# A change to a kernel

A Trainium2 kernel in Tile. Each change is traced through the code before it is run; then its result is given, and at the end why.

## The inputs

From the reference program:

~~~python
D_MODEL = 2048
BATCH = 1
SEQ = 256
DEPTH = 1
N_Q_HEADS = 32
N_KV_HEADS = 4
GROUP = N_Q_HEADS // N_KV_HEADS
HEAD_DIM = 64
ATTN_WIDTH = N_Q_HEADS * HEAD_DIM
KV_WIDTH = N_KV_HEADS * HEAD_DIM
WINDOW = 128
BLOCK = 128
NEG_INF = -1e30
N_BUCKETS = 32
MAX_DISTANCE = 128
LRU_WIDTH = D_MODEL
LRU_BLOCKS = 16
LRU_BLOCK_W = LRU_WIDTH // LRU_BLOCKS
CONV_WIDTH = 4
LRU_C = 8.0
D_FF = 4 * D_MODEL
EPS = 1e-6
IN_SPLITS = (LRU_WIDTH, LRU_WIDTH, ATTN_WIDTH, KV_WIDTH, KV_WIDTH, D_MODEL, D_MODEL)
IN_WIDTH = sum(IN_SPLITS)
DEPTH_2 = 2
HEAD_DIM_2 = 128
H_FOX = 6
H_DSA = 6
H_MEM = 4
D_FOX = H_FOX * HEAD_DIM_2
D_DSA = H_DSA * HEAD_DIM_2
D_MEMG = H_MEM * HEAD_DIM_2
D_MIX = D_FOX + D_DSA + D_MEMG
IDX_HEADS = 16
IDX_DIM = 64
INDEX_TOPK = 256
N_MEM = 256
Q_BLOCK = 128
ROPE_THETA = 10000.0
LN_EPS = 1e-5
ALPHA = (2 * DEPTH_2) ** 0.25
BETA = (8 * DEPTH_2) ** -0.25
NEG = -1e30
N_IN = sum(SPLITS)
_drawn_inputs = setup_inputs
def setup_inputs(seed=0):
    out = dict(first_inputs(seed))
    for name, value in second_inputs(seed + 1).items():
        if name != "x":
            out[name + "_2"] = value
    return out
def setup_inputs(seed=0):
    import zlib
    import numpy as np
    out = dict(_drawn_inputs(seed))
    spreads = {}
    factors = {'norm1_g': 8.0,
     'conv_b': 5.41,
     'lru_wa': 2.68,
     'lru_ba': 8.0,
     'lru_bx': 8.0,
     'attn_sinks': 8.0,
     'rel_bias': 3.42,
     'norm2_g': 5.761,
     'final_g': 2.689,
     'mem_2': 3.666,
     'b_forget_2': 40.752,
     'w_mem_kv_2': 3.523}
    for name, (base, spread) in spreads.items():
        noise = np.random.default_rng([zlib.crc32(name.encode()), seed]).standard_normal(out[name].shape)
        drawn = base * np.exp(spread * noise) if base else spread * noise
        out[name] = __import__('jax').numpy.asarray(drawn.astype(out[name].dtype))
    for name, factor in factors.items():
        out[name] = (out[name] * factor).astype(out[name].dtype)
    return out
~~~

## The kernel

This version passes the check below. Parts that the changes do not touch are left out, as marked.

~~~python
import math
from collections import deque
from contextlib import ExitStack
import numpy as np
import concourse.bass as bass
import concourse.tile as tile
from concourse import mybir
from concourse.masks import make_identity
F32 = mybir.dt.float32
F32R = mybir.dt.float32r
AF = mybir.ActivationFunctionType
OP = mybir.AluOpType
AX = mybir.AxisListType
P = 128
S = 256
D = 2048
KC = D // P
BIG = -1e30
LOW = -3e38
RAW = 3
HALF = 4
T4 = 5
SEGS = [(0, 8), (8, 16)]
MODE_A = 3
RATE = 0.5
PE_WAIT = 8
SKEW = 32
ALPHA = 4.0 ** 0.25
GELU = math.sqrt(2.0 / math.pi)
V_NAMES = ["norm1_g", "conv_w0", "conv_w1", "conv_w2", "conv_w3", "conv_b", "lru_ba", "lru_bx",
           "lru_lambda", "norm2_g", "final_g", "ln_gain0", "ln_gain1", "ln_bias0", "ln_bias1"]
V_AT = {n: 16 * i for i, n in enumerate(V_NAMES)}
V_BADA = 16 * len(V_NAMES)
V_W = V_BADA + 96
C_MASK, C_RC, C_RS, C_IC, C_IS, C_KS, C_DELTA = 0, 256, 512, 768, 1024, 1280, 1536
C_W = 1542
ORDER_2 = (["misc"] + [f"iq{i}" for i in range(8)] + [f"dq{i}" for i in range(6)]
           + [f"dk{i}" for i in range(6)] + [f"dv{i}" for i in range(6)]
           + [f"mq{i}" for i in range(4)] + [f"fq{i}" for i in range(6)]
           + [f"fk{i}" for i in range(6)] + [f"fv{i}" for i in range(6)]
           + [f"dg{i}" for i in range(6)] + [f"mg{i}" for i in range(4)]
           + [f"fg{i}" for i in range(6)])
BASE_2 = dict(fq=0, fk=768, fv=1536, fg=2304, f_logit=3072, dq=3078, dk=3846, dv=4614, dg=5382,
              iq=6150, ik=7174, iw=7238, mq=7254, mg=7766)
ORDER_1 = ([f"{a}{4 * g + i}" for g in range(4) for a in ("lx", "lg") for i in range(4)]
           + ["k0", "k1", "v0", "v1"] + [f"q{i}" for i in range(16)])
BASE_1 = dict(lx=0, lg=2048, q=4096, k=6144, v=6400, ga=6656, gb=8704)
class Unit:
    def __init__(self, src, rhs, evac, kc0=0, nk=KC, mode=2, load=None):
        self.rhs, self.evac, self.kc0, self.nk, self.mode = rhs, evac, kc0, nk, mode
        self.load = load or Load(src, nk)
        self.at = self.load.units * nk
        self.load.units += 1
        self.load.native = mode == 4
class Load:
    def __init__(self, src, nk):
        self.src, self.nk, self.units, self.raw, self.tag, self.done = src, nk, 0, None, "w", []
    @property
    def blocks(self):
        return self.units * self.nk
    @property
    def pieces(self):
        return 0 if self.native else (self.blocks + 7) // 8
class Job:
    def __init__(self, gen):
        self.gen, self.wants, self.over, self.after = gen, None, False, 0
    def step(self, now=0):
        try:
            self.wants = next(self.gen)
            self.after = now + PE_WAIT
        except StopIteration:
            self.over = True
class Net:
    def __init__(self, ctx, tc, t, out, taps=None):
        self.tc, self.nc, self.t, self.out, self.taps = tc, tc.nc, t, out, taps or {}
        pool = lambda name, **kw: ctx.enter_context(tc.tile_pool(name=name, bufs=1, **kw))
        self.sb = pool("sb")
        self.pp = pool("pp", space=bass.MemoryType.PSUM)
        self.dr = pool("dr", space=bass.MemoryType.DRAM)
        self.entries = []
        self.conc = 2
        self.n = 0
    def tile(self, shape, tag, bufs, dtype=F32):
        self.n += 1
        return self.sb.tile(shape, dtype, tag=tag, name=f"{tag}_{self.n}", bufs=bufs)
    def one(self, shape, name, dtype=F32):
        return self.sb.tile(shape, dtype, tag=name, name=name, bufs=1)
    def b32(self, shape, dtype=F32):
        return self.tile(shape, "b32", 3, dtype)
    def pair(self):
        return self.b32([P, KC, 2 * S], F32R)
    def b16(self, shape):
        return self.tile(shape, "b16", 2)
    def t4(self, shape):
        return self.tile(shape, "t4", T4)
    def t1(self):
        return self.tile([P, S], "t1", 6)
    def sm(self, w=16):
        return self.tile([P, 16], "sm", 8)[:, :w]
    def bank(self):
        self.n += 1
        return self.pp.tile([P, 512], F32, tag="sd", name=f"sd_{self.n}", bufs=5)
    def tt(self, out, a, b, op):
        self.nc.vector.tensor_tensor(out, a, b, op=op)
    def ts(self, out, a, s1, op0, s2=None, op1=None):
        if s2 is None:
            self.nc.vector.tensor_scalar(out, a, s1, None, op0=op0)
        else:
            self.nc.vector.tensor_scalar(out, a, s1, s2, op0=op0, op1=op1)
    def stt(self, out, a, s, b, op0, op1, accum=None):
        self.nc.vector.scalar_tensor_tensor(out, a, s, b, op0=op0, op1=op1, accum_out=accum)
    def act(self, out, a, func, **kw):
        self.nc.scalar.activation(out, a, func, **kw)
    def split(self, dst, src):
        n = dst.shape[-1] // 2
        hi = dst[..., :n]
        self.act(hi, src, AF.Copy)
        self.tt(dst[..., n:], src, hi.bitcast(F32), OP.subtract)
    def vec(self, name):
        return self.vecs[:, V_AT[name]:V_AT[name] + 16]
    def tap(self, name, ap):
        if name in self.taps:
            self.nc.sync.dma_start(self.taps[name], ap)
    def W(self, *a, **k):
        self.entries.append(("W", [Unit(*a, **k)]))
    def K(self, units):
        for u in units[1:]:
            u.load.tag = "t4"
        self.entries.append(("W", units))
    def G(self, col, early=False):
        self.entries.append(("G", (col, early)))
    def L(self, dst, src):
        self.entries.append(("L", (dst, src)))
    def X(self, fn, end=False):
        self.entries.append(("E" if end else "X", fn))
    def task(self, gen, first=False):
        self.tasks.insert(0 if first else len(self.tasks), Job(gen))
    def advance(self, pe, tasks=True):
        for job in self.evacs + (self.tasks[:self.conc] if tasks else []):
            if (job.wants == "pe") == pe and (not pe or self.now >= job.after):
                job.step(self.now)
        self.evacs = [j for j in self.evacs if not j.over]
        self.tasks = [j for j in self.tasks if not j.over]
    def flush(self):
        while self.evacs:
            for job in self.evacs:
                job.step()
            self.evacs = [j for j in self.evacs if not j.over]
    def drain(self, n=0):
        self.flush()
        while len(self.tasks) > n:
            for job in self.tasks[:self.conc]:
                job.step()
            self.tasks = [j for j in self.tasks if not j.over]
    def run(self):
        self.evacs, self.tasks, self.now = [], [], 0
        loads, conv = [], []
        for i, (kind, e) in enumerate(self.entries):
            if kind == "W":
                new = [u.load for u in e if u.at == 0]
                loads += new
                conv += [(i, x, p) for p in range(2) for x in new if p < x.pieces]
            elif kind in "GL":
                loads.append((kind, e))
                if kind == "G":
                    conv.append((i, e, 0))
        tiles = {}
        at = dict(load=0, conv=0, out=0, early=0, pieces=0)
        def load():
            while at["load"] < len(loads):
                e = loads[at["load"]]
                if isinstance(e, Load):
                    if at["out"] == RAW:
                        return
                    at["out"] += 1
                    e.raw = self.tile([P, D], "raw", RAW)
                    dst = e.raw[:, :e.blocks * P]
                    if e.units == 1:
                        self.nc.sync.dma_start(dst, e.src.rearrange("p k n -> p (k n)"))
                    else:
                        self.nc.sync.dma_start(dst.rearrange("p (u x) -> p u x", u=e.units),
                                               e.src.rearrange("u p k n -> p u (k n)"))
                elif e[0] == "L":
                    self.nc.sync.dma_start(e[1][0](), e[1][1])
                else:
                    col, early = e[1]
                    src = self.t["w_ada"][col]
                    if early:
                        if at["early"] == HALF - 1:
                            return
                        at["early"] += 1
                        pair = self.tile([P, 1024], "wh", HALF), self.tile([P, 1024], "wl", HALF)
                        for n, x in enumerate(pair):
                            self.nc.sync.dma_start(x, src[:, n * 1024:(n + 1) * 1024])
                        tiles[e[1]] = pair
                    else:
                        if at["out"] == RAW:
                            return
                        at["out"] += 1
                        tiles[e[1]] = self.tile([P, D], "raw", RAW)
                        self.nc.sync.dma_start(tiles[e[1]], src)
                at["load"] += 1
        def freed(what="out"):
            at[what] -= 1
            load()
        def product(e):
            col, early = e
            x = tiles.pop(e)
            dst = self.mod[:, col:col + 1]
            if early:
# ... lines 211 to 218 left out
        def convert(until, pieces):
            while at["conv"] < len(conv):
                i, e, p = conv[at["conv"]]
                if isinstance(e, tuple):
                    if i > until or e not in tiles:
                        return
                    at["conv"] += 1
                    product(e)
                    continue
                if e.raw is None:
                    return
                if e.tag == "w":
                    if at["pieces"] >= pieces:
                        return
                    at["pieces"] += 1
                    wh, wl = self.tile([P, 1024], "wh", HALF, F32R), self.tile([P, 1024], "wl", HALF, F32R)
                else:
                    wh, wl = (self.tile([P, 1024], "t4", T4, F32R) for _ in range(2))
                at["conv"] += 1
                src = e.raw[:, p * 1024:min(p * 1024 + 1024, e.blocks * P)]
                n = src.shape[-1]
                self.act(wh[:, :n], src, AF.Copy)
                self.tt(wl[:, :n], src, wh[:, :n].bitcast(F32), OP.subtract)
                e.done.append((wh, wl))
                if p == e.pieces - 1:
                    freed()
        load()
        order = [i for i, (kind, e) in enumerate(self.entries) if kind == "W"]
        later = dict(zip(order, order[2:] + [1 << 30] * 2))
        used, credit = 0, 0
        for i, (kind, e) in enumerate(self.entries):
            if kind in "XE":
                self.more = lambda: convert(i, used + HALF)
                if kind == "X":
                    self.more()
                else:
                    convert(i, 0)
                e()
                self.more()
            if kind != "W":
                continue
            u = e[0]
            end = u.at + u.nk
            need = 0 if u.mode == 4 else (end + 7) // 8 - u.at // 8
            own = 0 if u.mode == 4 else u.load.pieces - u.at // 8 if end == u.load.blocks else end // 8 - u.at // 8
            convert(i, used + need)
            self.advance(True)
            ps = self.mm(e)
            self.now += len(e) * e[0].nk
            for u in e:
                if u.mode == 4:
                    freed()
            nxt = next((k for k, _ in self.entries[i + 1:] if k in "WE"), "E")
            for n in range(2):
                credit += e[0].nk * len(e)
                self.advance(False, credit >= KC)
                credit -= KC * (credit >= KC)
                convert(later[i], used + HALF + ((own * (n + 1) + 1) // 2 if nxt == "W" else 0))
            used += own
            for u, p in zip(e, ps):
                parts = [p[:, :S]] + ([p[:, S:]] if u.mode == 2 else [])
                self.evacs.append(Job(u.evac(parts)))
        self.drain()
    def mm(self, units):
        mm = self.nc.tensor.matmul
        out = []
        for u in units:
            self.n += 1
            out.append(self.pp.tile([P, 512], F32, tag="mm", name=f"mm_{self.n}", bufs=3))
        for k in range(units[0].nk):
            for u, ps in zip(units, out):
                rhs = u.rhs()[:, u.kc0 + k]
                first, last = k == 0, k == u.nk - 1
                if u.mode == 4:
                    mm(ps[:, :S], u.load.raw[:, k * P:(k + 1) * P], rhs, start=first, stop=last)
                    continue
                at = u.at + k
                wh, wl = (x[:, at % 8 * P:at % 8 * P + P] for x in u.load.done[at // 8])
                if u.mode == 2:
                    mm(ps, wh, rhs, start=first, stop=False)
                else:
                    mm(ps[:, :S], wh, rhs[:, :S], start=first, stop=False)
                    mm(ps[:, :S], wh, rhs[:, S:], start=False, stop=False)
                mm(ps[:, :S], wl, rhs[:, :S], start=False, stop=last)
        return out
    def total(self, parts, out=None):
        if len(parts) == 1:
            if out is None:
                return parts[0]
            self.act(out, parts[0], AF.Copy)
            return out
        t = self.t1()
        self.act(t, parts[1], AF.Copy)
        yield
        out = t if out is None else out
        self.tt(out, t, parts[0], OP.add)
        return out
    def column_sums(self, accs):
        b = self.bank()
        last = len(accs[0]) - 1
        for n, acc in enumerate(accs):
            for qt in range(2):
                c = 2 * n + qt
                for m in range(last + 1):
                    self.nc.tensor.matmul(b[:, c:c + 1], acc[m][:, qt * P:(qt + 1) * P], self.ones[:, 0:1],
                                          start=m == 0, stop=m == last)
        return b
    def over_partitions(self, dst, col):
        for qt in range(2):
            self.nc.tensor.matmul(dst[:, qt * P:(qt + 1) * P], col[:, qt:qt + 1].to_broadcast([P, P]), self.ident,
                                  start=True, stop=True)
    def rsqrt(self, v, eps):
        w = self.sm(8)
        u, y, z = w[:, 0:2], w[:, 2:4], w[:, 4:6]
        self.ts(u, v, eps, OP.add)
        self.act(y, u, AF.Sqrt)
        self.nc.vector.reciprocal(y, y)
        self.tt(z, y, y, OP.mult)
        self.stt(z, u, -0.5, z, OP.mult, OP.mult)
        self.stt(y, z, 1.5, y, OP.add, OP.mult)
        return y
    def rms(self, acc):
        b = self.column_sums([acc])
        y = self.rsqrt(b[:, 0:2], 1e-6)
        r = self.bank()[:, :S]
        self.over_partitions(r, y)
        return r
    def warm_sqrt(self):
        self.act(self.zero2, self.zero, AF.Sqrt)
    def attend(self, seg, scores, bias, sink, values, done):
# ... lines 349 to 359 left out
        for j in range(2):
            for qt, keys, at in seg:
                c = 2 * j + qt
                if bias is None:
                    nc.vector.tensor_reduce(mx[:, c:c + 1], ss[j][:, at:at + keys], axis=AX.X, op=OP.max)
                else:
                    nc.vector.tensor_tensor_reduce(s[:, j, at:at + keys], ss[j][:, at:at + keys],
                                                   bias(j, qt, keys), 1.0, LOW, OP.add, OP.max,
                                                   mx[:, c:c + 1])
        if sink is None:
# ... lines 370 to 422 left out
    def start(self):
# ... lines 424 to 455 left out
        self.kvm = self.dr.tile([2, 2, P, 1024], F32, tag="kvm", name="kvm")
# ... lines 457 to 494 left out
    def chunks(self, first, affine, last):
        got = {}
        for n in range(KC + 2):
            if n < KC:
                got[n] = first(n)
            if n >= 1 and n - 1 < KC:
                affine(n - 1, got[n - 1])
            if n >= 2:
                last(n - 2, got.pop(n - 2))
    def small(self):
# ... lines 505 to 511 left out
        x, e, s, z, acc, l = (self.sm() for _ in range(6))
# ... lines 513 to 528 left out
        self.skew = self.dr.tile([32, SKEW, 384], F32, tag="skew", name="skew")
        nc.scalar.dma_start(self.skew, rows[:32, None, :384].to_broadcast([32, SKEW, 384]))
    def log1p(self, out, e, s, z, acc):
        self.ts(s, e, 2.0, OP.add)
        self.nc.vector.reciprocal(s, s)
        self.tt(s, s, e, OP.mult)
        self.tt(z, s, s, OP.mult)
        self.ts(acc, z, 1.0 / 15, OP.mult)
        for n in (13, 11, 9, 7, 5, 3):
            self.stt(acc, acc, 1.0 / n, z, OP.add, OP.mult)
        self.stt(acc, acc, 1.0, s, OP.add, OP.mult)
        self.ts(out, acc, 2.0, OP.mult)
    def to_rows(self, vt, dst, c):
        yield "pe"
        b = self.bank()
        for kt in range(2):
            self.nc.tensor.transpose(b[:, kt * P:(kt + 1) * P], vt[:, kt * P:(kt + 1) * P], self.ident)
        yield
        self.act(dst[:, :, c:c + P], b[:, :S].rearrange("p (a b) -> p a b", a=2), AF.Copy)
# ... lines 548 to 562 left out
    def split_begin(self):
        self.part = self.b32([P, 32, S])
    def part_unit(self, name, seg, first, last, load):
        kind, n = name[:2], int(name[2:])
        part = lambda: self.part[:, n + 16 * (kind == "lg")]
        def evac(parts):
            yield
            v = parts[0]
            if first:
                self.act(part(), v, AF.Copy)
            elif not last:
                self.tt(part(), part(), v, OP.add)
            else:
                yield from (self.lx_done if kind == "lx" else self.lg_done)(n, part(), v)
# ... lines 577 to 614 left out
    def lru_group(self, g):
# ... lines 616 to 618 left out
        w = [self.tile([P, 4, P], "lw", 1), self.scr[:, 7680:].rearrange("p (a b) -> p a b", a=4)]
# ... lines 620 to 622 left out
        for _ in range(3):
# ... lines 624 to 671 left out
    def k_unit(self, n):
        def evac(parts):
            yield
            if n == 0:
                kv = self.tile([P, 1542], "blk", 1)
                self.kd = kv[:, :1024].rearrange("p (a b) -> p a b", a=4)
                self.va = kv[:, 1024:1536].rearrange("p (a b) -> p a b", a=2)
            k = yield from self.total(parts)
            yield
            for j in range(2):
                for d in range(2):
                    self.act(self.kd[64 * d:64 * d + 64, 2 * n + j], k[64 * j:64 * j + 64], AF.Copy)
        return evac
    def v_unit(self, n):
        def evac(parts):
            yield
            v = yield from self.total(parts, self.t1())
            yield from self.to_rows(v, self.va, n * P)
        return evac
    def q_unit(self, n):
        def evac(parts):
            yield
            if n == 0:
                self.q = self.b16([P, KC, S])
                self.attp = None
                self.attended = []
            q = yield from self.total(parts)
            yield
            self.act(self.q[:, n], q, AF.Copy, scale=0.125)
            self.task(self.local_attention(n))
        return evac
# ... lines 703 to 713 left out
        def scores(j, qt, keys, out):
            r = slice(64 * j, 64 * j + 64)
            nc.tensor.matmul(out, self.q[r, n, qt * P:(qt + 1) * P], self.kd[r, g, :keys], start=True, stop=True)
        def values(j, o):
            return lambda kt: self.va[:, kt, 64 * g:64 * g + 64], o[64 * j:64 * j + 64, :S]
        def done(o):
            if self.attp is None:
                self.act(self.q[:, n], o[:, :S], AF.Copy)
                self.attended.append(n)
            else:
                self.split(self.attp[:, n], o[:, :S])
        yield from self.attend([(0, P, 0), (1, S, P)], scores, lambda j, qt, keys: bt[:, j, S - keys:],
                               (self.sinks[:, 2 * n:2 * n + 2], self.sinks[:, 32 + 2 * n:34 + 2 * n]), values, done)
    def block1(self):
        t = self.t
        mem = [(l, i) for l in range(2) for i in range(8)]
        gs = deque(x for kc in range(KC) for x in (16 + kc, kc))
        done = [0]
        def g(n, early=False):
            for _ in range(n):
                if gs:
                    self.G(gs.popleft(), early)
                    if len(gs) % 2 == 0:
                        kc = done[0]
                        done[0] += 1
                        self.X(lambda kc=kc: self.task(self.h_chunk(kc)))
# ... lines 740 to 752 left out
        def whole(name):
            self.W(t["w_in"][ORDER_1.index(name)], lambda: self.h, unit[name[0]](int(name[1:])), mode=3)
        rest = deque(range(32, 96))
        owed = [0.0]
        def some(rate):
            owed[0] += rate
            while owed[0] >= 1 and rest:
                owed[0] -= 1
                self.G(rest.popleft())
# ... lines 762 to 780 left out
        def ga_evac(n):
            def evac(parts):
                yield
                th = yield from self.total(parts)
                yield
                self.act(self.part[:, 16 + n], th, AF.Tanh, scale=0.5)
            return evac
        def ya_evac(n):
            def evac(parts):
                yield
                v = yield from self.total(parts)
                yield
                ya = self.part[:, 16 + n]
                self.stt(ya, ya, 1.0, v, OP.add, OP.mult)
            return evac
        def gb_evac(n):
            def evac(parts):
                yield
                th = yield from self.total(parts)
                yield
                self.act(self.part[:, n], th, AF.Tanh, scale=0.5)
            return evac
        def yb_evac(n):
            def evac(parts):
                yield
                if n == 0:
                    self.mg = self.pair()
                v = yield from self.total(parts)
                m = self.t1()
                self.stt(m, self.part[:, n], 1.0, v, OP.add, OP.mult)
                self.tt(m, m, self.part[:, 16 + n], OP.add)
                yield
                self.act(self.mg[:, n, :S], m, AF.Copy)
                yield
                self.tt(self.mg[:, n, S:], m, self.mg[:, n, :S].bitcast(F32), OP.subtract)
            return evac
        def wo_evac(n):
            def evac(parts):
                yield
                if n == 14:
                    self.warm_sqrt()
                x = self.x[:, n]
                for p in parts:
                    self.stt(x, p, self.gate1[:, n:n + 1], x, OP.mult, OP.add)
                yield from self.squares(n)
            return evac
# ... lines 827 to 829 left out
        def lru_ready():
            self.flush()
            self.lru_over = getattr(self, "lru_over", False)
            self.tap("h", self.h[:, :, :S].bitcast(F32))
            while not self.lru_over:
                for job in self.tasks[:self.conc]:
                    job.step()
                self.tasks = [j for j in self.tasks if not j.over]
# ... lines 838 to 841 left out
        def att_pair():
            self.tap("rec", self.rec[:, :, :S].bitcast(F32))
            self.attp = self.pair()
            done = list(self.attended)
            def convert():
                for n in done:
                    self.split(self.attp[:, n], self.q[:, n])
                    yield
            self.task(convert())
# ... lines 851 to 855 left out
        def att_ready():
            self.drain()
            self.x = self.b16([P, KC, S])
            self.nc.scalar.dma_start(self.x, t["xT"])
# ... lines 860 to 863 left out
        def merged_ready():
            self.flush()
            self.tap("att", self.attp[:, :, :S].bitcast(F32))
            self.tap("merged", self.mg[:, :, :S].bitcast(F32))
            self.tap("mod0", self.mod[:, :48])
            self.gate1 = self.one([P, 16], "gate1")
            self.tt(self.gate1, self.mod[:, 32:48], self.vecs[:, V_BADA + 32:V_BADA + 48], OP.add)
            self.ts(self.gate1, self.gate1, 0.5, OP.mult)
# ... lines 872 to 884 left out
            def first(kc):
                v = self.t1()
                self.tt(v, self.x[:, kc], r, OP.mult)
                return v
            def affine(kc, v):
                if kc % 3 == 2:
                    self.ts(v, v, a[:, kc:kc + 1], OP.mult, m[:, 48 + kc:49 + kc], OP.add)
                else:
                    self.act(v, v, AF.Identity, scale=a[:, kc:kc + 1], bias=m[:, 48 + kc:49 + kc])
                self.act(self.h[:, kc, :S], v, AF.Copy)
            def last(kc, v):
                self.tt(self.h[:, kc, S:], v, self.h[:, kc, :S].bitcast(F32), OP.subtract)
# ... lines 897 to 933 left out
        def ff1(c):
            units = [(t["w_ff1"][16 * c + n], h, f1_evac(c, n)) for n in range(16)]
            if c == 0:
                self.K([Unit(*u) for u in units[:2]])
                units = units[2:]
            for u in units:
                some(0.55)
                self.W(*u)
        def ff2(c):
            for n in range(16):
                self.W(t["w_ff2"][c, n], lambda: hid[c], f2_evac(c, n))
        def gate2():
            self.load_cons()
            self.gate2 = self.one([P, 16], "gate2")
            self.tt(self.gate2, self.mod[:, 80:96], self.vecs[:, V_BADA + 80:V_BADA + 96], OP.add)
            self.xs = self.b16([P, KC, S])
        ff1(0)
        ff1(1)
        while rest:
            self.G(rest.popleft())
        self.X(gate2)
        ff2(0)
# ... lines 956 to 961 left out
    def squares(self, n):
        x = self.x[:, n]
        if n == 0:
            self.act(self.r1, x, AF.Square)
            return
        q = self.t1()
        self.act(q, x, AF.Square)
        if n == 15:
            self.sq = q
            return
        yield
        self.tt(self.r1, self.r1, q, OP.add)
    def rope(self, out, v, c, s, scale=None):
        w = self.t1()
        k = {} if scale is None else dict(scale=scale)
        self.act(w[:64], v[64:], AF.Copy, **k)
        self.act(w[64:], v[:64], AF.Copy, **k)
        if scale is None:
            self.tt(out, v, c, OP.mult)
        else:
            self.stt(out, v, scale, c, OP.mult, OP.mult)
        yield
        self.tt(w, w, s, OP.mult)
        self.tt(out, out, w, OP.add)
    def load_cons(self):
        cons = self.tile([P, 1542], "blk", 1)
        self.nc.scalar.dma_start(cons, self.t["cons"])
        at = lambda c, n=S: cons[:, c:c + n]
        self.mask, self.rc, self.rs, self.ic, self.isn = (at(c) for c in (C_MASK, C_RC, C_RS, C_IC, C_IS))
        self.ks, self.delta = at(C_KS), at(C_DELTA, 6)
    def layer(self, l):
        nc, t = self.nc, self.t
        L = {}
        def begin():
            if l == 0:
# ... lines 997 to 1001 left out
                def residual():
                    for n in range(0, 16, 4):
                        yield
                        for m in range(n, n + 4):
                            self.tt(self.x[:, m], self.x[:, m], self.r1, OP.mult)
                    self.tap("xb2", self.x)
                self.task(residual())
            a, b, w = self.b32([P, 8192]), self.b32([P, 8192]), self.b16([P, 4096])
            rows = lambda x, at, n: x[:, at * S:(at + n) * S].rearrange("p (a b) -> p a b", a=n)
            L.update(dq=rows(a, 0, 6), dk=rows(a, 6, 6), kmem=rows(a, 12, 4), iq=rows(a, 16, 8),
                     fq=rows(a, 16, 6), fk=rows(a, 22, 6), mq=rows(a, 28, 4))
            two = lambda at, n: b[:, at:at + 2 * n].rearrange("p (a b) -> p a b", a=2)
            L.update(dv=two(0, 768), fv=two(1536, 768), vmem=two(3072, 512), y=rows(b, 16, 16))
            L.update(kpad=w[:, 0:512].rearrange("p (a b) -> p a b", a=2), sc=w[:, 512:896], sel=w[:, 896:1280],
                     wi=w[:, 1280:1312], cl=w[:, 1536:1792], cr=w[:, 1792:2048],
                     rel=[w[:, 2048:2560], w[:, 2560:3072]], csh=w[:, 3072:3328], s12=w[:, 3328:3840],
                     s4=w[:, 3840:4096])
            nc.scalar.dma_start(L["kmem"], self.kvm[l, 0].rearrange("p (a b) -> p a b", a=4))
            nc.scalar.dma_start(L["vmem"], self.kvm[l, 1].rearrange("p (a b) -> p a b", a=2))
# ... lines 1021 to 1025 left out
        def whole(parts, out=None, scale=None):
            if l == 0:
                v = yield from self.total(parts, self.t1())
                out = v if out is None else out
                if scale is None:
                    self.tt(out, v, self.r1, OP.mult)
                else:
                    self.stt(out, v, scale, self.r1, OP.mult, OP.mult)
                return out
            if scale is None:
                return (yield from self.total(parts, self.t1() if out is None else out))
            v = yield from self.total(parts)
            self.ts(out, v, scale, OP.mult)
            return out
        def misc_evac(parts):
            yield
            v = yield from whole(parts)
            k, w = self.t1(), self.t1()
            yield
            self.act(w[0:32], v[32:64], AF.Copy)
            self.act(w[32:64], v[0:32], AF.Copy)
            u, z = self.t1(), self.t1()
            self.act(u[0:16], v[96:112], AF.Copy, scale=0.25)
            self.act(z[0:6], v[64:70], AF.Copy)
            self.tt(k[:64], v[:64], self.ic[:64], OP.mult)
            yield
            self.tt(w[:64], w[:64], self.ks[:64], OP.mult)
            self.tt(k[:64], k[:64], w[:64], OP.add)
            self.ts(z[0:6], z[0:6], self.bfor[:, l:l + 1], OP.add)
            self.task(forget(z))
            yield "pe"
            b = self.bank()
            for qt in range(2):
                nc.tensor.transpose(b[:, 16 * qt:16 * qt + 16], u[0:16, qt * P:(qt + 1) * P], self.ident[:16, :16])
            yield
            for d in range(2):
                self.act(L["kpad"][32 * d:32 * d + 32, d], k[0:32], AF.Copy)
                self.act(L["kpad"][64 + 32 * d:96 + 32 * d, d], k[32:64], AF.Copy)
            nc.vector.tensor_copy(L["wi"], b[:, :32])
        def forget(z):
            e, r, q, acc = (self.t1()[:6] for _ in range(4))
            z = z[:6]
            yield
            self.stt(e, z, -1.0, z, OP.mult, OP.max)
            yield
            self.act(e, e, AF.Exp, scale=-1.0)
            yield
            self.log1p(r, e, r, q, acc)
            self.stt(z, z, 0.0, r, OP.min, OP.subtract)
            nc.gpsimd.memset(q, 1.0)
            yield
            nc.vector.tensor_tensor_scan(L["cl"][0:6], q, z, 0.0, OP.mult, OP.add)
            yield
            self.act(L["cr"][32:38], L["cl"][0:6], AF.Copy, scale=-1.0)
        def index():
            for i in range(8):
                yield "pe"
                bs = []
                for qt in range(2):
                    keys = (qt + 1) * P
                    b = self.bank()
                    o = b[:, :2 * keys].rearrange("p (a b) -> p a b", a=2)
                    nc.tensor.matmul(o, L["iq"][:, i, qt * P:(qt + 1) * P], L["kpad"][:, :, :keys],
                                     start=True, stop=True)
                    bs.append(b)
                yield
                for qt in range(2):
                    keys = (qt + 1) * P
                    self.act(L["rel"][qt][:, :2 * keys], bs[qt][:, :2 * keys], AF.Relu, scale=0.125)
                yield
                for qt in range(2):
                    keys, at = (qt + 1) * P, qt * P
                    for d in range(2):
                        w = L["wi"][:, 16 * qt + 2 * i + d:16 * qt + 2 * i + d + 1]
                        base = self.mask[:, S - keys:] if i == 0 and d == 0 else L["sc"][:, at:at + keys]
                        self.stt(L["sc"][:, at:at + keys], L["rel"][qt][:, d * keys:(d + 1) * keys], w, base,
                                 OP.mult, OP.add)
            for r in range(8):
                for at, keys in ((0, P), (P, S)):
                    m = self.sm(8)
                    nc.vector.max(m, L["sc"][:, at:at + keys])
                    nc.vector.match_replace(L["sc"][:, at:at + keys], m, L["sc"][:, at:at + keys], LOW)
                yield
            self.ts(L["sel"], L["sc"], LOW, OP.is_equal, 1.0, OP.subtract)
            for at, keys in ((0, P), (P, S)):
                self.stt(L["sel"][:, at:at + keys], L["sel"][:, at:at + keys], -BIG, self.mask[:, S - keys:],
# ... lines 1112 to 1114 left out
        def heads(q, k, v, h, y):
            def scores(j, qt, keys, out):
                nc.tensor.matmul(out, L[q][:, h + j, qt * P:(qt + 1) * P], L[k][:, h + j, :keys],
                                 start=True, stop=True)
            def values(j, o):
                return lambda kt: L[v][:, kt, (h + j) * P:(h + j + 1) * P], o[:, j * S:(j + 1) * S]
            def done(o):
                self.act(L["y"][:, y + h:y + h + 2], o.rearrange("p (a b) -> p a b", a=2), AF.Copy)
            return scores, values, done
        def dsa(h):
            scores, values, done = heads("dq", "dk", "dv", h, 6)
            while "indexed" not in L:
                yield
            yield from self.attend(causal, scores, lambda j, qt, keys: L["sel"][:, qt * P:qt * P + keys],
                                   None, values, done)
        def mem(h):
            scores, values, done = heads("mq", "kmem", "vmem", h, 12)
            yield from self.attend([(0, S, 0), (1, S, S)], scores, None, None, values, done)
        def fox(h):
            _, values, done = heads("fq", "fk", "fv", h, 0)
            rh = []
            for j in range(2):
                r = self.t1()
                self.ts(r, L["cr"], self.delta[:, h + j:h + j + 1], OP.mult)
                rh.append(r)
            def scores(j, qt, keys, out):
                nc.tensor.matmul(out, L["fq"][:, h + j, qt * P:(qt + 1) * P], L["fk"][:, h + j, :keys],
                                 start=True, stop=False)
                nc.tensor.matmul(out, L["cl"][:, qt * P:(qt + 1) * P], rh[j][:, :keys], start=False, stop=True)
            yield from self.attend(causal, scores, lambda j, qt, keys: self.mask[:, S - keys:], None, values, done)
        scale = P ** -0.5
        def evac(kind, n):
            def iq(parts):
                yield
                v = yield from whole(parts)
                yield
                yield from self.rope(L["iq"][:, n], v, self.ic, self.isn)
                if n == 7:
                    self.task(index())
            def dq(parts):
                yield
                v = yield from whole(parts)
                yield
                yield from self.rope(L["dq"][:, n], v, self.rc, self.rs, scale)
            def dk(parts):
                yield
                v = yield from whole(parts)
                yield
                yield from self.rope(L["dk"][:, n], v, self.rc, self.rs)
            def v(parts):
                yield
                x = yield from whole(parts)
                yield from self.to_rows(x, L[kind], n * P)
                if n == 5:
                    for h in (0, 2, 4):
                        self.task((dsa if kind == "dv" else fox)(h))
            def fk(parts):
                yield
                yield from whole(parts, L["fk"][:, n])
            def q(parts):
                yield
                yield from whole(parts, L[kind][:, n], scale)
                if kind == "mq" and n == 3:
                    self.task(mem(0))
                    self.task(mem(2))
            def gate(parts):
                yield
                at = n + dict(fg=0, dg=6, mg=12)[kind]
                g = yield from whole(parts)
                th = self.t1()
                yield
                self.act(th, g, AF.Tanh, scale=0.5)
                yield
                y = L["y"][:, at]
                self.stt(g, th, 1.0, g, OP.add, OP.mult)
                self.stt(y, g, 0.5, y, OP.mult, OP.mult)
                if kind == "fg":
                    yield
                    self.split(L["yp"][:, at], y)
            return dict(misc=misc_evac, iq=iq, dq=dq, dk=dk, dv=v, fv=v, fk=fk, fq=q, mq=q, dg=gate, mg=gate,
                        fg=gate)[kind]
        def pairs():
            for n in range(6, 16):
                self.split(L["yp"][:, n], L["y"][:, n])
                yield
        def before_fg():
            self.drain()
            L["yp"] = self.pair()
            self.task(pairs())
        units = []
        for i, name in enumerate(ORDER_2):
            kind = name.rstrip("0123456789")
            unit = (t["w_in_2"][l, i], lambda: self.xp, evac(kind, int(name[len(kind):] or 0)))
            if name == "fg0":
                self.X(before_fg)
            elif name in ("dq0", "fq0", "dg0"):
                self.X(self.flush)
            if l == 1 and i < 2:
                units.append(Unit(*unit))
                if i == 1:
                    self.K(units)
            else:
                self.W(*unit)
        def after():
            self.drain()
            self.tap(f"ycat{l}", L["y"])
        def sums(n):
            d = self.x[:, n]
            if n == 15:
                self.sq = self.t1()
                self.act(self.sq, d, AF.Square)
            elif n:
                self.tt(L["s12"][:, :S], L["s12"][:, :S], d, OP.add)
                q = self.t1()
                self.act(q, d, AF.Square)
                yield
                self.tt(L["s12"][:, S:], L["s12"][:, S:], q, OP.add)
            else:
                self.act(L["s12"][:, :S], d, AF.Copy)
                self.act(L["s12"][:, S:], d, AF.Square)
        def first_sums():
            s4, x = L["s4"], self.x
            self.tt(s4, x[:, 0], x[:, 1], OP.add)
            self.tt(s4, s4, x[:, 2], OP.add)
            self.tt(s4, s4, x[:, 3], OP.add)
            yield "pe"
            b = self.bank()
            nc.tensor.matmul(b[:, :S], self.ones, s4, start=True, stop=True)
            yield
            self.act(L["csh"], b[:, :S], AF.Copy, scale=4.0)
            for n in range(4):
                yield
                self.tt(x[:, n], x[:, n], L["csh"], OP.subtract)
                yield from sums(n)
        def o_evac(n):
            def evac(parts):
# ... lines 1251 to 1260 left out
                if n > 3:
                    while "shift" not in L:
                        yield
                    self.tt(z, z, L["csh"], OP.subtract)
                    yield
                    yield from sums(n)
# ... lines 1267 to 1270 left out
        def norm():
            self.flush()
            s1, s2 = L["s12"][:, :S], L["s12"][:, S:]
            b = self.column_sums([[s1, self.x[:, 15]], [s2, self.sq]])
            w = self.sm()
# ... lines 1276 to 1288 left out
            def first(n):
                u = self.t1()
                self.tt(u, x[:, n], mr[:, :S], OP.subtract)
                self.tt(u, u, mr[:, S:], OP.mult)
                return u
            def affine(n, u):
                self.act(self.x[:, n], u, AF.Identity, scale=gain[:, n:n + 1], bias=bias[:, n:n + 1])
                if l == 0:
                    self.act(self.xp[:, n, :S], self.x[:, n], AF.Copy)
                elif n % 4 == 3:
                    nc.sync.dma_start(self.out.rearrange("(k p) t -> p k t", p=P)[:, n - 3:n + 1],
                                      self.x[:, n - 3:n + 1])
            def last(n, u):
                if l == 0:
                    self.tt(self.xp[:, n, S:], self.x[:, n], self.xp[:, n, :S].bitcast(F32), OP.subtract)
# ... lines 1304 to 1306 left out
def body(tc, t, out, taps=None, blocks=2):
    with ExitStack() as ctx:
        net = Net(ctx, tc, t, out, taps)
        ctx.enter_context(tc.manual_schedule())
        net.start()
        net.block1()
        if blocks > 1:
            for l in range(2):
                net.layer(l)
        net.run()
def tiled(w):
    k, n = w.shape
    return np.ascontiguousarray(w.reshape(k // P, P, n // P, P).transpose(2, 1, 0, 3))
def feat(x):
    return np.ascontiguousarray(x.T.reshape(KC, P, S).transpose(1, 0, 2))
# ... lines 1322 to 1326 left out
    def table(half):
        f = (np.float32(10000.0) ** (-np.arange(half, dtype=np.float32) / np.float32(half))).astype(np.float32)
        a = pos[:, None] * f[None, :]
        return np.cos(a).T.astype(np.float32), np.sin(a).T.astype(np.float32)
# ... lines 1331 to 1340 left out
def buckets():
    rel = 255 - np.arange(384)
    ok = (rel >= 0) & (rel < 128)
    r = np.clip(rel, 0, 127)
    large = 16 + (np.log(np.maximum(r, 1).astype(np.float32) / np.float32(16)) / np.float32(math.log(8.0))
                  * np.float32(16)).astype(np.int32)
    b = np.where(r < 16, r, np.minimum(large, 31))
    hot = np.zeros((32, 768), np.float32)
    hot[b[ok], np.arange(384)[ok]] = 1.0
    hot[:, 384:] = np.where(ok, 0.0, BIG)
    return hot
# ... lines 1352 to 1354 left out
        kind = name.rstrip("0123456789")
# ... lines 1356 to 1393 left out
def kernel(**inputs):
    import concourse.bacc as bacc
    from concourse.bass_utils import run_bass_kernel_spmd
    nc = bacc.Bacc("TRN2", target_bir_lowering=False, num_devices=1, dynamic_dma_scratch_size=1024)
    arrays = {f"in_{k}": v for k, v in layout(inputs).items()}
    t = {k[3:]: nc.dram_tensor(k, v.shape, F32, kind="ExternalInput").ap() for k, v in arrays.items()}
    out = nc.dram_tensor("out", (D, S), F32, kind="ExternalOutput").ap()
    with tile.TileContext(nc) as tc:
        body(tc, t, out)
    r = run_bass_kernel_spmd(nc, [arrays], core_ids=[0])
    return np.ascontiguousarray(r.results[0]["out"].T)[None]
~~~

## The check

Each version is built for the chip and then run in the instruction-level simulator with its race detector on. The run must end, and the outputs must be finite and agree with the reference within bounds. A version can fail by a data race, a semaphore race, a deadlock, NaN or inf, wrong values, a read of memory that it has not written, or a refusal by the build. The simulator fills memory that was never written with NaN and refuses most reads of bytes that still belong to an earlier tile. Tile gives a tile its slot at its first write; tiles of one tag take their slots in the order in which the code first writes them, while other ready work may be reordered; a deadlock over slots is found when the kernel is built. The race detector takes semaphore waits and drains, with what follows from them, as order. Queue order serves between TensorE's matmuls and transposes, except in the row-tile case below; on another engine it does not order a compute instruction's write after an earlier compute instruction's read, whatever the distance. It also counts as data races, when nothing orders them, two engines on one PSUM bank and 32-partition quadrant, reads included; two matmuls from different row tiles of one tiling mode into one bank and quadrant; and two Pool instructions in which different Q7 cores both read or both write the same 16 partitions, the cores being counted from each operand's start partition. A wait on an engine's compute instruction covers its earlier compute instructions. Most reads of SBUF or PSUM bytes last written under another tensor's name are refused, padding included.

## Change 1, to the kernel above

~~~diff
--- before.py
+++ after.py
@@ -136,7 +136,7 @@
     def task(self, gen, first=False):
         self.tasks.insert(0 if first else len(self.tasks), Job(gen))
     def advance(self, pe, tasks=True):
-        for job in self.evacs + (self.tasks[:self.conc] if tasks else []):
+        for job in self.evacs[::-1] + (self.tasks[:self.conc] if tasks else []):
             if (job.wants == "pe") == pe and (not pe or self.now >= job.after):
                 job.step(self.now)
         self.evacs = [j for j in self.evacs if not j.over]
@@ -164,7 +164,7 @@
                 loads.append((kind, e))
                 if kind == "G":
                     conv.append((i, e, 0))
-        tiles = {}
+        tiles, pending = {}, deque()
         at = dict(load=0, conv=0, out=0, early=0, pieces=0)
         def load():
             while at["load"] < len(loads):
@@ -238,8 +238,12 @@
                 src = e.raw[:, p * 1024:min(p * 1024 + 1024, e.blocks * P)]
                 n = src.shape[-1]
                 self.act(wh[:, :n], src, AF.Copy)
-                self.tt(wl[:, :n], src, wh[:, :n].bitcast(F32), OP.subtract)
                 e.done.append((wh, wl))
+                pending.append((e, p, src, wh[:, :n], wl[:, :n]))
+        def settle(n=0):
+            while len(pending) > n:
+                e, p, src, wh, wl = pending.popleft()
+                self.tt(wl, src, wh.bitcast(F32), OP.subtract)
                 if p == e.pieces - 1:
                     freed()
         load()
@@ -248,13 +252,17 @@
         used, credit = 0, 0
         for i, (kind, e) in enumerate(self.entries):
             if kind in "XE":
-                self.more = lambda: convert(i, used + HALF)
+                def more():
+                    settle()
+                    convert(i, used + HALF)
+                    settle()
+                self.more = more
                 if kind == "X":
-                    self.more()
+                    more()
                 else:
                     convert(i, 0)
                 e()
-                self.more()
+                more()
             if kind != "W":
                 continue
             u = e[0]
@@ -262,6 +270,7 @@
             need = 0 if u.mode == 4 else (end + 7) // 8 - u.at // 8
             own = 0 if u.mode == 4 else u.load.pieces - u.at // 8 if end == u.load.blocks else end // 8 - u.at // 8
             convert(i, used + need)
+            settle(max(0, at["pieces"] - used - need))
             self.advance(True)
             ps = self.mm(e)
             self.now += len(e) * e[0].nk
@@ -273,6 +282,7 @@
                 credit += e[0].nk * len(e)
                 self.advance(False, credit >= KC)
                 credit -= KC * (credit >= KC)
+                settle()
                 convert(later[i], used + HALF + ((own * (n + 1) + 1) // 2 if nxt == "W" else 0))
             used += own
             for u, p in zip(e, ps):
~~~

### Trace

1. Hunks in order.
 - `advance`: `self.evacs[::-1]` steps the newest evacuation job first. It touches emission order on ACT and DVE, and first-write order in tags such as `t1` (6 slots).
 - `pending` is a new deque.
 - `convert`: the DVE subtract into `wl` and the `freed()` call move into `settle(n)`, which leaves the `n` newest. Tags `wh`/`wl` (HALF=4), `t4` (5) and `raw` (3) are involved.
 - X/E entries: `more` is settle, convert, settle.
 - Before `mm`: `settle(max(0, at["pieces"] - used - need))`.
 - Between `advance(False)` and the look-ahead `convert`: `settle()`.

2. Is every `wl` written before the matmul that reads it? `at["pieces"]` counts only tag `w`. Suppose used=10, need=2 and pieces=14: 2 stay pending, pieces 12 and 13, while 10 and 11 are settled. For a `K` pair, conversion order is w0, t4_0, w1, t4_1, because `conv` runs p outside x. Anything converted beyond the needed pieces is newer, and there are at least `n` such items (t4 pieces only add to them). The `n` left are therefore never needed ones. At pieces = used+need, n=0 and all are settled. That closes the read.

3. Can delayed `freed()` starve `convert` so that `u.load.done` is short? The in-loop `settle()` runs just before look-ahead `convert`, so every finished raw is released first and up to three are loaded. If a load held a single nk=8 unit, one piece, the look-ahead would reach 3 instead of 4 before `e.raw is None` returns. The next unit needs 1. For 16-block loads, 2 loads give 4 pieces and the next unit needs 2. X entries settle on both sides. No shortage appears in these cases.

4. Does a deferred `wl` ask for a slot held by a later matmul? The look-ahead bound is `used + HALF + own`, which after `used += own` is at most 4 beyond the consumed pieces. Each `wl` written before the matmul has a slot that is unused or released by work already emitted. The raw tile also lives until its subtract, but `at["out"]` is decremented only there, so the count stays within 3. The mode 4 raws were already released out of order with converted ones. No cycle here.

5. The reversed `advance` comes next. A plain W job is appended at the end of its entry, takes steps 1 and 2 during the next W, and 3 and 4 during the one after. Does an `n == 0` allocation (`self.q`, `kv`, `self.mg`) now come after its user? The n=0 job reaches step 2 before job 1 is appended, so these close. `self.K` appends two jobs at once. For `f1_evac` the deciding lines are left out and are not guessed at. The other pair is misc with iq0 in layer l=1.

6. Layer l=1, `t1` tiles by step, all mode 2, so `total` has a yield.
 - misc: step 1 nothing. Step 2 writes t_m. Step 3 writes v_m, the last read of t_m, and calls `k, w = self.t1(), self.t1()` without a write. Step 4 writes w_m, u, z, then `self.tt(k[:64], v[:64], self.ic[:64], OP.mult)`, which is the first write of k and the last read of v_m.
 - iq: step 2 writes t_i. Step 3 writes v_i and finishes t_i. Step 4, `rope`, writes w_i, and `self.tt(out, v, c, OP.mult)` finishes v_i. Step 5 finishes w_i.
 A slot is taken at the first write.

7. Schedule: entry K appends [misc, iq0]. Entry iq1 gives both steps 1 and 2, then appends iq1. Entry iq2 gives misc and iq0 steps 3 and 4, and iq1 steps 1 and 2. The `advance(True)` calls skip these jobs because `wants` is None. No X entry stands between; the first `self.X(self.flush)` is at dq0.

8. The old order in the round with misc at 4, iq0 at 4 and iq1 at 2:
 - Live at entry: v_m, v_i (2).
 - misc writes w_m, u, z, k: 6 live, then v_m is finished, leaving 5.
 - iq0 writes w_i: 6 live, then v_i is finished, leaving 5.
 - iq1 writes t_1: 6.
 The peak is exactly the 6 slots of `return self.tile([P, S], "t1", 6)`, so the count agrees with code that builds.

9. The new order is iq1, iq0, misc:
 - iq1 writes t_1: v_m, v_i, t_1 (3).
 - iq0 writes w_i: 4, then v_i is finished, leaving v_m, t_1, w_i (3).
 - misc writes w_m, u, z: 6.
 - misc writes k: a seventh tile.
 Which release can serve k? v_m is read by this very instruction. t_1 is last read in iq1's step 3, the next round. w_i is last read in iq0's step 5, the `tt(w, w, s)` and `tt(out, out, w)` on DVE of a later round. w_m, u and z are read later still by misc. Every release stands behind k.

10. Could ready work be pulled ahead of k? The body enters `tc.manual_schedule()`, whose name and use say that code order is kept. The releasing DVE instructions of `rope` then sit behind the k multiply on the same in-order queue; the Trainium skill's TensorE page describes VectorE as strict FIFO. The release of t_1 also needs v_1, a later `t1` tile. So k waits on instructions behind itself. If the scheduler did reorder, w_i could be released first; the printed code does not show that.

11. Layer l=0 for comparison: misc goes alone, and iq0 is at step 2 when misc is at step 4. t_0, v_m, w_m, u, z, k make 6, which fits exactly. At the next round iq0's v_0 joins w_m, u, z, k, t_0: also 6 before t_0 is released. The paired start in l=1 is what adds the seventh. Tasks that hold `t1` could only raise the counts.

12. Races and values: the reordered evacuations write disjoint columns, and Tile supplies the waits. `squares` keeps n=0 before n=1, since their jobs are two steps apart. No wrong sum appears.

13. Weighing: the deferred subtracts close through `settle` before `mm`. The reversed evacuation order needs seven live `t1` tiles with six slots at misc step 4 of layer 1, a circular wait over slots that should be found at build. What remains uncertain is the left-out `f1_evac` pair and how strictly the manual schedule holds order. The forecast is a deadlock.

Verdict before the run: it deadlocks (chance of passing: 9 in 100).

### Result

The version deadlocked.

~~~text
DeadlockException: Deadlock detected!
Tile raw_3109_21766 (needed by I-21767, InstDMACopy from kernel.py::179) is waiting for a slot of tag 'raw' of pool 'sb' (bufs=3); all of that tag's slots are held by raw_3059_21435, raw_3086_21650, raw_3098_21703.
Tile t1_3096_21700 (needed by I-21721, InstTensorTensor from kernel.py::104) is waiting for a slot of tag 't1' of pool 'sb' (bufs=6); all of that tag's slots are held by t1_3091_21658, t1_3097_21701, t1_3102_21709, t1_3103_21711, t1_3104_21717, t1_3105_21718.
Tile mm_3121_21786 (needed by I-21787, InstMatmult from kernel.py::308) is waiting for a slot of tag 'mm' of pool 'pp' (bufs=3); all of that tag's slots are held by mm_3085_21616, mm_3095_21665, mm_3108_21726.
If the tiles on a line above must be live at the same time, raise bufs= for their tag or give some of them another tag.
  line 1411, in kernel: with tile.TileContext(nc) as tc:
~~~

## Trying a fix

Steps 9 and 10 found it: t1_3096 is k; the holders are v_m (t1_3091), w_m (t1_3097), t_1 (t1_3102), w_i (t1_3103), u and z (t1_3104, t1_3105). The reversal in advance is the faulty line; sharing k with v_m alone would leave iq1's v_1 seventh.

~~~diff
--- before.py
+++ after.py
@@ -137,5 +137,5 @@
         self.tasks.insert(0 if first else len(self.tasks), Job(gen))
     def advance(self, pe, tasks=True):
-        for job in self.evacs[::-1] + (self.tasks[:self.conc] if tasks else []):
+        for job in self.evacs + (self.tasks[:self.conc] if tasks else []):
             if (job.wants == "pe") == pe and (not pe or self.now >= job.after):
                 job.step(self.now)
~~~

Oldest first, misc writes k and finishes v_m before iq0 writes w_i, and iq0 finishes v_i before iq1 writes t_1, so the peak is six again. The deferred subtracts and settle stay. They take no t1 tile, and each is emitted before the matmul that needs it. The rest of layer 1 has not yet been built with them, so a second slot fault there is the remaining risk, a small one. Chance of passing: 90 in 100.

The patched version passed the check.

The pass confirms that six `t1` slots suffice with oldest-first stepping, with the deferred subtracts kept; the patched version was not run on a chip. It cures the build's deadlock, but gives up one part of the change, the newest-first order in `advance`. The forecast's fear of a second slot fault in layer 1 did not come true. That `v_1` would be seventh remains a count that no run tested.

## Why change 1 failed

A slot is taken at a tile's first write, so under a kept code order the live tiles must fit at every first write, unless a release can run without the waiting instruction. The rule comes from the check's terms, `bufs` 6 and `tc.manual_schedule()`.

Before the change the older job of the pair came first. misc released v_m at its k multiply before iq0's `rope` took a slot, and iq0 released v_i before iq1 took one. That order kept the peak at six.

On a chip. The build stops while the instructions are being ordered, so no program exists and nothing reaches a chip.

The trace in hindsight. Steps 6 to 9 decided it, and their count holds. Step 10 left open whether the scheduler could release w_i early; the deadlock settles that here, since w_i's slot was still held. The left-out `f1_evac` pair, set aside in step 5, was not what stopped the build. Step 12 is wrong that the evacuations write disjoint columns: `squares` adds the squares of columns 1 to 14 into the one `self.r1`. Those adds are read-modify-writes that Tile keeps in order, so its finding of no wrong sum still stands. Steps 2 to 4, on `wl` and `freed`, are borne out: the patched version keeps the deferral and passes, so the raw and mm lines of the message were consequences of the `t1` wait.

To carry over. When a change alters the order in which interleaved jobs are emitted under a manual schedule, recount the live tiles of each shared tag at every first write and ask whether a slot can be released without the instruction that waits, above all where two jobs start in the same entry and the old order just filled the slots.
